# Start-up phase: conditioning (adaLN) projections, their bias path and PSUM banks, and the order and queues of the early loads

A Trainium2 kernel in raw Bass, reviewed for correctness before it was run.

## The reference

~~~python
import math
import jax, jax.numpy as jnp
from jax import lax
import numpy as np
D_MODEL = 1024
BATCH = 1
SEQ = 128
DEPTH = 1
DEC_BATCH = 1
DEC_SEQ = 512
PAST_LEN = 256
GRID_W = 64
N_HEADS = 8
HEAD_DIM = 64
V_HEAD_DIM = 2 * HEAD_DIM
Q_WIDTH = N_HEADS * 2 * HEAD_DIM
ATTN_WIDTH = N_HEADS * V_HEAD_DIM
ROPE_AXIS_DIM = HEAD_DIM // 2
ROPE_BASE = 10000.0
Q_BLOCK = 128
CHUNK = 128
GMLP_WIDTH = D_MODEL
N_GMLP_GROUPS = 8
GMLP_GROUP_DIM = GMLP_WIDTH // N_GMLP_GROUPS
N_EXPERTS = 16
EC_CAPACITY_FACTOR = 2
D_EXPERT = 2048
IN_WIDTH = 2 * Q_WIDTH + ATTN_WIDTH + 2 * GMLP_WIDTH + 2 * D_MODEL
EPS = 1e-6
kernel_name = "hybrid_diffattn_gmlp_ecmoe_prefix_step"
def rms_norm(x, g):
    xf = x.astype(jnp.float32)
    y = xf * lax.rsqrt(jnp.mean(xf * xf, axis=-1, keepdims=True) + EPS)
    return (y * g.astype(jnp.float32)).astype(x.dtype)
def layer_norm(x, g, b):
    xf = x.astype(jnp.float32)
    mu = jnp.mean(xf, axis=-1, keepdims=True)
    var = jnp.mean(jnp.square(xf - mu), axis=-1, keepdims=True)
    y = (xf - mu) * lax.rsqrt(var + EPS)
    return (y * g.astype(jnp.float32) + b.astype(jnp.float32)).astype(x.dtype)
def lambda_init_for(layer):
    return 0.8 - 0.6 * math.exp(-0.3 * layer)
def rope_2d(n_tokens, dtype):
    rows = n_tokens // GRID_W
    row = jnp.broadcast_to(jnp.arange(rows, dtype=jnp.float32)[:, None], (rows, GRID_W)).reshape(-1)
    col = jnp.broadcast_to(jnp.arange(GRID_W, dtype=jnp.float32)[None, :], (rows, GRID_W)).reshape(-1)
    half = ROPE_AXIS_DIM // 2
    inv_freq = ROPE_BASE ** (-jnp.arange(half, dtype=jnp.float32) / half)
    ar = row[:, None] * inv_freq
    ac = col[:, None] * inv_freq
    ang = jnp.concatenate([ar, ar, ac, ac], axis=-1)
    cos = jnp.cos(ang)[:, None, None, :].astype(dtype)
    sin = jnp.sin(ang)[:, None, None, :].astype(dtype)
    return cos, sin
def apply_rope(x, cos, sin):
    x1, x2, x3, x4 = jnp.split(x, 4, axis=-1)
    rot = jnp.concatenate([-x2, x1, -x4, x3], axis=-1)
    return x * cos + rot * sin
def diff_attention(q, k, v, lam):
    B, N = q.shape[0], q.shape[1]
    nb = N // Q_BLOCK
    scale = HEAD_DIM ** -0.5
    kf = k.astype(jnp.float32)
    vf = v.astype(jnp.float32)
    qb = q.reshape(B, nb, Q_BLOCK, N_HEADS, 2, HEAD_DIM).transpose(1, 0, 2, 3, 4, 5)
    def block(qblk):
        s = jnp.einsum('bqhsd,bkhsd->bshqk', qblk.astype(jnp.float32), kf) * scale
        p = jax.nn.softmax(s, axis=-1)
        a = p[:, 0] - lam * p[:, 1]
        return jnp.einsum('bhqk,bkhv->bqhv', a, vf)
    o = lax.map(block, qb)
    return o.transpose(1, 0, 2, 3, 4).reshape(B, N, N_HEADS, V_HEAD_DIM).astype(v.dtype)
def spatial_gating(zu, zv, ln_g, ln_b, w_sp, b_sp):
    B, N, _ = zu.shape
    zu = jax.nn.gelu(zu)
    zv = layer_norm(jax.nn.gelu(zv), ln_g, ln_b)
    zc = zv.reshape(B, N // CHUNK, CHUNK, N_GMLP_GROUPS, GMLP_GROUP_DIM)
    sp = jnp.einsum('gpq,bnqgc->bnpgc', w_sp, zc) + b_sp.T[:, :, None]
    return zu * sp.reshape(B, N, GMLP_WIDTH)
def token_mixer(h, lp, lambda_init, rope, ctx_kv):
    B, N, _ = h.shape
    proj = h @ lp['w_in']
    offs = np.cumsum([Q_WIDTH, Q_WIDTH, ATTN_WIDTH, GMLP_WIDTH, GMLP_WIDTH, D_MODEL]).tolist()
    q, k, v, zu, zv, g_a, g_b = jnp.split(proj, offs, axis=-1)
    q = rms_norm(q.reshape(B, N, N_HEADS, 2, HEAD_DIM), lp['q_norm_g'])
    k = rms_norm(k.reshape(B, N, N_HEADS, 2, HEAD_DIM), lp['k_norm_g'])
    v = v.reshape(B, N, N_HEADS, V_HEAD_DIM)
    if rope is not None:
        cos, sin = rope
        q = apply_rope(q, cos, sin)
        k = apply_rope(k, cos, sin)
    if ctx_kv is not None:
        k_all = jnp.concatenate([ctx_kv[0].astype(k.dtype), k], axis=1)
        v_all = jnp.concatenate([ctx_kv[1].astype(v.dtype), v], axis=1)
    else:
        k_all, v_all = k, v
    f32 = jnp.float32
    lam = (jnp.exp(jnp.sum(lp['lambda_q1'].astype(f32) * lp['lambda_k1'].astype(f32)))
           - jnp.exp(jnp.sum(lp['lambda_q2'].astype(f32) * lp['lambda_k2'].astype(f32)))
           + lambda_init)
    o_a = diff_attention(q, k_all, v_all, lam)
    o_a = (rms_norm(o_a, lp['subln_g']) * (1.0 - lambda_init)).reshape(B, N, ATTN_WIDTH)
    o_b = spatial_gating(zu, zv, lp['gmlp_ln_g'], lp['gmlp_ln_b'], lp['w_spatial'], lp['b_spatial'])
    merged = jax.nn.sigmoid(g_a) * o_a + jax.nn.sigmoid(g_b) * o_b
    return merged @ lp['w_out'], k, v
def expert_choice_moe(h, w_router, w_gate, w_up, w_down):
    B, N, D = h.shape
    cap = max(1, EC_CAPACITY_FACTOR * N // N_EXPERTS)
    aff = jax.nn.softmax((h @ w_router).astype(jnp.float32), axis=-1)
    gates, idx = lax.top_k(aff.transpose(0, 2, 1), cap)
    def one(hb, gb, ib):
        xe = hb[ib]
        hid = jax.nn.silu(jnp.einsum('ecd,edf->ecf', xe, w_gate)) * jnp.einsum('ecd,edf->ecf', xe, w_up)
        ye = jnp.einsum('ecf,efd->ecd', hid, w_down) * gb[..., None].astype(hb.dtype)
        return jnp.zeros_like(hb).at[ib.reshape(-1)].add(ye.reshape(-1, D))
    return jax.vmap(one)(h, gates, idx)
def trunk_layer(x, cond, lp, lambda_init, rope, ctx_kv):
    m = jax.nn.silu(cond) @ lp['w_ada'] + lp['b_ada']
    shift1, scale1, gate1, shift2, scale2, gate2 = jnp.split(m[:, None, :], 6, axis=-1)
    h = rms_norm(x, lp['norm1_g']) * (1.0 + scale1) + shift1
    mix, k, v = token_mixer(h, lp, lambda_init, rope, ctx_kv)
    x = x + gate1 * mix
    h2 = rms_norm(x, lp['norm2_g']) * (1.0 + scale2) + shift2
    x = x + gate2 * expert_choice_moe(h2, lp['w_router'], lp['w_gate_e'], lp['w_up_e'], lp['w_down_e'])
    return x, k, v
def setup_inputs(seed: int = 0) -> dict:
    key = jax.random.key(seed)
    ks = jax.random.split(key, 32)
    f32 = jnp.float32
    nrm = lambda k, shape, s: jax.random.normal(k, shape, f32) * s
    D = D_MODEL
    return {
        'x_prompt': nrm(ks[0], (BATCH, SEQ, D), 1.0),
        'x_sample': nrm(ks[1], (DEC_BATCH, DEC_SEQ, D), 1.0),
        'cache_k': nrm(ks[2], (DEC_BATCH, DEPTH, PAST_LEN, N_HEADS, 2, HEAD_DIM), 1.0),
        'cache_v': nrm(ks[3], (DEC_BATCH, DEPTH, PAST_LEN, N_HEADS, V_HEAD_DIM), 1.0),
        'c': nrm(ks[4], (DEC_BATCH, D), 1.0),
        'c_ctx': nrm(ks[5], (D,), 1.0),
        'w_ada': nrm(ks[6], (DEPTH, D, 6 * D), D ** -0.5),
        'b_ada': nrm(ks[7], (DEPTH, 6 * D), 0.02),
        'norm1_g': 1.0 + nrm(ks[8], (DEPTH, D), 0.02),
        'norm2_g': 1.0 + nrm(ks[9], (DEPTH, D), 0.02),
        'w_in': nrm(ks[10], (DEPTH, D, IN_WIDTH), D ** -0.5),
        'q_norm_g': 1.0 + nrm(ks[11], (DEPTH, HEAD_DIM), 0.02),
        'k_norm_g': 1.0 + nrm(ks[12], (DEPTH, HEAD_DIM), 0.02),
        'lambda_q1': nrm(ks[13], (DEPTH, HEAD_DIM), 0.1),
        'lambda_k1': nrm(ks[14], (DEPTH, HEAD_DIM), 0.1),
        'lambda_q2': nrm(ks[15], (DEPTH, HEAD_DIM), 0.1),
        'lambda_k2': nrm(ks[16], (DEPTH, HEAD_DIM), 0.1),
        'subln_g': 1.0 + nrm(ks[17], (DEPTH, V_HEAD_DIM), 0.02),
        'gmlp_ln_g': 1.0 + nrm(ks[18], (DEPTH, GMLP_WIDTH), 0.02),
        'gmlp_ln_b': nrm(ks[19], (DEPTH, GMLP_WIDTH), 0.02),
        'w_spatial': nrm(ks[20], (DEPTH, N_GMLP_GROUPS, CHUNK, CHUNK), CHUNK ** -0.5),
        'b_spatial': 1.0 + nrm(ks[21], (DEPTH, N_GMLP_GROUPS, CHUNK), 0.02),
        'w_out': nrm(ks[22], (DEPTH, D, D), D ** -0.5),
        'w_router': nrm(ks[23], (DEPTH, D, N_EXPERTS), D ** -0.5),
        'w_gate_e': nrm(ks[24], (DEPTH, N_EXPERTS, D, D_EXPERT), D ** -0.5),
        'w_up_e': nrm(ks[25], (DEPTH, N_EXPERTS, D, D_EXPERT), D ** -0.5),
        'w_down_e': nrm(ks[26], (DEPTH, N_EXPERTS, D_EXPERT, D), D_EXPERT ** -0.5),
    }
def reference(x_prompt, x_sample, cache_k, cache_v, c, c_ctx, w_ada, b_ada, norm1_g, norm2_g, w_in,
              q_norm_g, k_norm_g, lambda_q1, lambda_k1, lambda_q2, lambda_k2, subln_g, gmlp_ln_g,
              gmlp_ln_b, w_spatial, b_spatial, w_out, w_router, w_gate_e, w_up_e, w_down_e):
    rope_lat = rope_2d(x_sample.shape[1], x_sample.dtype)
    cond_ctx = c_ctx[None, :]
    xp, xs = x_prompt, x_sample
    new_k, new_v = [], []
    for l in range(DEPTH):
        lp = {
            'w_ada': w_ada[l], 'b_ada': b_ada[l], 'norm1_g': norm1_g[l], 'norm2_g': norm2_g[l],
            'w_in': w_in[l], 'q_norm_g': q_norm_g[l], 'k_norm_g': k_norm_g[l],
            'lambda_q1': lambda_q1[l], 'lambda_k1': lambda_k1[l],
            'lambda_q2': lambda_q2[l], 'lambda_k2': lambda_k2[l], 'subln_g': subln_g[l],
            'gmlp_ln_g': gmlp_ln_g[l], 'gmlp_ln_b': gmlp_ln_b[l],
            'w_spatial': w_spatial[l], 'b_spatial': b_spatial[l], 'w_out': w_out[l],
            'w_router': w_router[l], 'w_gate_e': w_gate_e[l], 'w_up_e': w_up_e[l], 'w_down_e': w_down_e[l],
        }
        lam_init = lambda_init_for(l)
        xp, kp, vp = trunk_layer(xp, cond_ctx, lp, lam_init, None, None)
        new_k.append(kp)
        new_v.append(vp)
        xs, _, _ = trunk_layer(xs, c, lp, lam_init, rope_lat, (cache_k[:, l], cache_v[:, l]))
    new_cache_k = jnp.stack(new_k, axis=1)
    new_cache_v = jnp.stack(new_v, axis=1)
    return (xp, xs, new_cache_k, new_cache_v)
_drawn_inputs = setup_inputs
def setup_inputs(seed=0):
    import zlib
    import numpy as np
    out = dict(_drawn_inputs(seed))
    spreads = {}
    factors = {'norm1_g': 3.367,
     'norm2_g': 2.952,
     'q_norm_g': 8.0,
     'k_norm_g': 3.112,
     'lambda_q1': 4.781,
     'lambda_k1': 5.044,
     'lambda_q2': 4.768,
     'lambda_k2': 4.994,
     'subln_g': 3.882,
     'gmlp_ln_g': 5.567,
     'gmlp_ln_b': 5.296,
     'b_spatial': 4.607}
    for name, (base, spread) in spreads.items():
        noise = np.random.default_rng([zlib.crc32(name.encode()), seed]).standard_normal(out[name].shape)
        drawn = base * np.exp(spread * noise) if base else spread * noise
        out[name] = __import__('jax').numpy.asarray(drawn.astype(out[name].dtype))
    for name, factor in factors.items():
        out[name] = (out[name] * factor).astype(out[name].dtype)
    return out
~~~

## The kernel before

This version passed the check below.

Parts that the change does not touch are left out, as marked.

~~~python
from contextlib import ExitStack
import numpy as np
import concourse.bass as bass
from concourse import mybir
F32 = mybir.dt.float32
F32R = mybir.dt.float32r
U32 = mybir.dt.uint32
ALU = mybir.AluOpType
ACT = mybir.ActivationFunctionType
AX = mybir.AxisListType
P = 128
D = 1024
KT = D // P
LAT = 512
CTX = 128
NL = LAT // P
NT = NL + CTX // P
TOK = LAT + CTX
PAST = 256
NPAST = PAST // P
H = 8
HD = 64
VD = 128
G = 8
E = 16
FE = 2048
CAP_L = 2 * LAT // E
CAP_C = 2 * CTX // E
CAP = CAP_L + CAP_C
GRID_W = 64
EPS = 1e-6
LAMBDA_INIT = 0.8 - 0.6
CW = 512
CK = 4
NRAW = 3
NRAWX = 3
NRAWE = NRAW + NRAWX
NR = 6
NP = 3
NSPLIT = 4
BLOCKS = ([("ada", a) for a in range(4)]
# ... lines 42 to 44 left out
COLUMN = {"q": 0, "k": 2, "v": 4, "zu": 6, "zv": 8, "ga": 10, "gb": 12}
NB = len(BLOCKS)
FIRST_WO = NB - 2
PRE = 2 * NB
EC = 24
GATES = [4, 5, 10, 11]
VEC = {0: 0, 1: 0, 2: 1, 3: 1, 6: 2, 7: 2, 8: 3, 9: 3}
EXPERT_SLOT = [(PRE + j) % NRAW for j in range(NRAW)] + list(range(NRAW, NRAWE))
RAW_BEFORE = [len(range(s, PRE, NRAW)) for s in range(NRAW)] + [0] * NRAWX
SPATIAL_AFTER = BLOCKS.index(("ada", 8))
# ... lines 55 to 58 left out
AMID_TILE = 1
SPLIT = [n for n in range(PRE) if BLOCKS[n // 2][0] != "ada"]
SPLIT_AT = {n: i for i, n in enumerate(SPLIT)}
NSP = len(SPLIT)
# ... lines 63 to 68 left out
    for b, (kind, j) in enumerate(BLOCKS[:FIRST_WO]):
        if is_in(kind):
            plan += [(b, t, "act") for t in range(NT)]
        if b == SPATIAL_AFTER:
            plan += [("sp", i, "dve") for i in range(2 * NT)]
    return plan
PIECES = piece_plan()
PIECE_AT = {(a, i): n for n, (a, i, _) in enumerate(PIECES)}
RING = 6
H_CHUNK = {2: 0, 4: 1}
def emptied_before(n, who):
    return sum(1 for p in PIECES[:n] if p[2] == who)
STAGED = [(b, t) for b, (kind, _) in enumerate(BLOCKS) if kind in ("v", "ga", "zu", "gb") for t in range(NT)]
STAGE_AT = {s: n for n, s in enumerate(STAGED)}
NSTAGE = 3
def stores_of(n):
    b, t = STAGED[n]
    kind = BLOCKS[b][0]
    return (2 if kind == "v" and t == NL else 1) if kind in ("v", "ga") else 0
# ... lines 88 to 91 left out
NU = H * NT
def unit_keys(u):
    return (0, NPAST + NL) if u % NT < NL else (NPAST + NL, 1)
EARLY_QK = 2
# ... lines 96 to 110 left out
TRANSPOSED = transposed_plan()
# ... lines 112 to 117 left out
SG_STEP = {4 * fb + 2: fb for fb in range(4)}
HID_STEP = {4 * fb + 4: fb for fb in range(4)}
HT_STEP = {4 * fb + 5: fb for fb in range(4)}
HTO_STEP = {4 * fb + 6: fb for fb in range(4)}
YE_STEP = 20
XT_STEP = {17: 0, 18: 1}
XM_STEP = {18: 0, 19: 1}
XH_STEP = {19: 0, 20: 1}
XL_STEP = {21: 0, 22: 1}
AHEAD = NSPLIT - 1
STEPS = [("M", 0), ("M", 1), ("T", 0), ("T", 1), ("M", 2), ("M", 3), ("W", 0, 0), ("W", 0, 1), ("N", 0), ("R", 0), ("T", 2), ("M", 4),
# ... lines 129 to 132 left out
GROUP = [range(NL), range(NL, NT)]
# ... lines 134 to 139 left out
def constants():
# ... lines 141 to 143 left out
    col = np.tile(np.arange(GRID_W, dtype=np.float32), LAT // GRID_W)[:, None] * inv
# ... lines 145 to 159 left out
def trunk_program(nc, A, O_y, O_ys, O_k, O_v):
    def scratch(name, shape):
        return nc.dram_tensor(name, shape, F32, kind="Internal").ap()
# ... lines 163 to 198 left out
    at = [base]
    def place(name, shape, dt=F32, offset=None):
        size = 4 * int(np.prod(shape[1:]))
        o = at[0] if offset is None else offset
# ... lines 203 to 205 left out
        return nc.alloc_sbuf_tensor_at(name, list(shape), dt, offset=o)
    raw = place("raw", [P, NRAW, CK, CW])
    w_hi = place("w_hi", [P, NSPLIT, CK, CW], F32R)
    w_lo = place("w_lo", [P, NSPLIT, CK, CW], F32R)
    MID = at[0]
    h_hi = place("h_hi", [P, KT, TOK], F32R)
    h_lo = place("h_lo", [P, KT, TOK], F32R)
    LOW = at[0]
    ident = place("ident_sb", [P, P])
    cols = place("cols", [P, 40])
    mcol = place("mcol", [P, 4, KT, 2])
    amp1 = place("amp1", [P, KT, 2])
    amp2 = place("amp2", [P, KT, 2])
    var = place("var", [P, 40])
    root = place("root", [P, 40])
    rstd = place("rstd", [P, 40])
    newton = place("newton", [P, 40])
    lam = place("lam", [P, 8])
    w_r = place("w_r", [P, KT, E])
    g_sub = place("g_sub", [P, VD])
    KEEP = at[0]
# ... lines 227 to 236 left out
    wspT = place("wspT", [P, G, P])
    stage = place("stage", [P, NSTAGE, CW])
    WORK = at[0]
    qk_raw = [place(f"qk_raw{i}", [P, NT, CW]) for i in range(2)]
    qk_swp = [place(f"qk_swp{i}", [P, NT, CW]) for i in range(2)]
    qk_sq = place("qk_sq", [P, NT, CW])
    lamv = place("lamv", [P, 4, HD], offset=WORK + 4 * 4 * NT * CW)
    x_in = place("x_in", [P, NT, D], offset=WORK)
    x_junk = place("x_junk", [P, D], offset=WORK + 4 * NT * D)
    rows40 = place("rows40", [40, P], offset=WORK + 4 * NT * D + 4096)
    w_sp = place("w_sp", [P, G, P], offset=WORK + 4 * NT * D + 8192)
    ob = place("ob", [P, NT, D], offset=WORK)
    ln_g = place("ln_g", [P, D], offset=WORK + 4 * NT * D)
    ln_b = place("ln_b", [P, D], offset=WORK + 4 * NT * D + 4096)
    p_0 = place("p_0", [P, NP, PAST + LAT], offset=MID)
    at[0] = MID + 4 * NP * (PAST + LAT)
    p_1 = place("p_1", [P, NP, PAST + LAT])
    aT = place("aT", [P, 2, PAST + LAT])
    qT_hi = place("qT_hi", [P, 2, TOK], F32R)
# ... lines 256 to 314 left out
    bank_all = nc.alloc_psum_tensor("banks", [P, 8, CW], F32)
    def bank(i):
        return bank_all[:, i, :]
    with ctx:
        def sem(name):
            return ctx.enter_context(nc.semaphore(name))
# ... lines 321 to 370 left out
        def _(sp):
            def load(n):
                m = n - NRAW
                if m >= 0 and BLOCKS[m // 2][0] == "ada":
                    sp.wait_ge(ada_done, 2 * BLOCKS[m // 2][1] + m % 2 + 1)
                elif m >= 0:
                    sp.wait_ge(lo_done, SPLIT_AT[m] + 1)
                src = chunk_source(n) if n < PRE else expert_source(0, n - PRE)
                sp.dma_start(raw[:, n % NRAW], src).then_inc(raw_in[n % NRAW], 16)
            for i, name in enumerate(["c", "c_ctx", "norm1_g", "norm2_g"]):
                v = A[name]
                flat = v.rearrange("(k p) -> k p", p=P) if len(v.shape) == 1 else v.rearrange("z (k p) -> (z k) p", p=P)
                sp.dma_start(rows40[8 * i:8 * i + 8, :], flat).then_inc(rows_in, 16)
            sp.dma_start(rows40[32:40, :], A["b_spatial"].rearrange("z g p -> (z g) p")).then_inc(rows_in, 16)
            sp.dma_start(ident[:, :], A["ident"]).then_inc(rows_in, 16)
            load(0)
            load(1)
            sp.dma_start(x_in[:, 0:NL, :], x_l).then_inc(x_load, 16)
            sp.dma_start(x_in[:, NL:NT, :], x_c).then_inc(x_load, 16)
            sp.dma_start(hilo[:, :], A["hilo"]).then_inc(const_in, 16)
            sp.dma_start(pick[:, :, :].rearrange("p a b -> p (a b)"), A["pick"]).then_inc(const_in, 16)
            sp.dma_start(b12[:, :], A["b_ada"].rearrange("z (a n) -> (z a) n", n=CW)).then_inc(const_in, 16)
            load(2)
            for i, name in enumerate(["q_norm_g", "k_norm_g"]):
                sp.dma_start(tab[:, i, :, :, :].rearrange("p a t d -> p (a t d)"), A["rope"]).then_inc(lam_in, 16)
                sp.dma_start(gain[:, i, :], A[name].broadcast_to([P, HD])).then_inc(lam_in, 16)
            for i, name in enumerate(["lambda_q1", "lambda_k1", "lambda_q2", "lambda_k2"]):
                sp.dma_start(lamv[:, i, :], A[name].broadcast_to([P, HD])).then_inc(lam_in, 16)
            sp.dma_start(g_sub[:, :], A["subln_g"].broadcast_to([P, VD])).then_inc(lam_in, 16)
            sp.dma_start(w_sp[:, :, :], A["w_spatial"].rearrange("z g p q -> p (z g) q")).then_inc(wsp_in, 16)
            sp.dma_start(w_r[:, :, :], A["w_router"].rearrange("z (k p) e -> p (z k) e", p=P)).then_inc(wr_in, 16)
            def load_head(h):
                p = h % 2
                if h >= 2:
                    sp.wait_ge(pv_done, NT * (h - 1))
                c = slice(h * P, h * P + P)
                sp.dma_start(q_h[p][:, :, :], tiles(q_d)[:, :, c]).then_inc(qkv_in[p], 16)
                sp.dma_start(k_h[p][:, 0:NPAST], ck[:, :, h, :]).then_inc(qkv_in[p], 16)
                sp.dma_start(k_h[p][:, NPAST:], tiles(k_d)[:, :, c]).then_inc(qkv_in[p], 16)
                sp.dma_start(v_h[p][:, 0:NPAST], cv[:, :, h, :]).then_inc(qkv_in[p], 16)
# ... lines 411 to 429 left out
            sp.wait_ge(grow_out[1], 32)
            sp.wait_ge(conv_ready, 12)
            sp.wait_ge(piece_done, len(PIECES))
            sp.wait_ge(stage_mul, multiplied(len(STAGED) - 1))
            load_gates(0)
            load_head(1)
# ... lines 436 to 442 left out
            for i in range(2):
                sp.dma_start(gate1[:, i, :], gate_d[i, 0:1, :].broadcast_to([P, D])).then_inc(gate1_in, 16)
            for t in range(NT):
                sp.wait_ge(merged, t + 1)
# ... lines 447 to 453 left out
            for i in range(NRAW, NRAWE):
                sp.dma_start(raw_slot(i), expert_source(0, i)).then_inc(raw_in[i], 16)
            sp.dma_start(gate2[0:CAP_L, :], gate_d[0, 1:2, :].broadcast_to([CAP_L, D])).then_inc(gate2_in, 16)
            sp.dma_start(gate2[CAP_L:CAP, :], gate_d[1, 1:2, :].broadcast_to([CAP_C, D])).then_inc(gate2_in, 16)
            def expert_loads(e, last):
                for i in range(EC):
# ... lines 460 to 473 left out
        def _(act):
            def hi(n):
                act.wait_ge(raw_in[n % NRAW], raw_count(n))
                slot = split_slot(n) if n < PRE else (n - PRE) % NSPLIT
                before = split_before(n) if n < PRE else SPLIT[n - PRE - NSPLIT]
                if before is not None:
                    wait_read(act, before)
                nc.scalar.activation(w_hi[:, slot], raw[:, n % NRAW], ACT.Copy).then_inc(hi_done, 1)
            def ahead(b):
                hi(2 * b + 2)
                hi(2 * b + 3)
            def take_root(n, width, c=0):
                act.wait_ge(var_ready, n + 1)
                nc.scalar.activation(root[:, c:c + width], var[:, c:c + width], ACT.Sqrt).then_inc(root_done, 1)
            act.wait_ge(cols_ready, 1)
            nc.scalar.activation(cond[:, :, 0:2], cols[:, 0:16].rearrange("p (a k) -> p k a", k=KT), ACT.Silu).then_inc(cond_ready, 1)
            act.wait_ge(x_load, 32)
            for t in range(NT):
                if t >= 1:
                    act.wait_ge(ssum_ready, t)
                nc.scalar.activation(x_junk[:, :], x_in[:, t, :], ACT.Square, accum_out=newton[:, t:t + 1]).then_inc(ssum_ready, 1)
            take_root(0, NT)
            roots = [1]
            qk_pending = []
            for b in range(FIRST_WO):
                kind, j = BLOCKS[b]
# ... lines 500 to 503 left out
                    nc.scalar.activation(lam[:, 2:4], lam[:, 0:2], ACT.Exp).then_inc(lam_exps, 1)
                if qk_pending:
                    take_root(roots[0], 8 * NT)
                    roots[0] += 1
                    qk_pending.clear()
                if kind == "ga" and j == 0:
                    take_root(roots[0], NT)
                    roots[0] += 1
                if kind == "ada":
                    act.wait_ge(ada_done, 2 * j + 2)
                    if j >= 2:
                        act.wait_ge(conv_done, j - 1)
                    nc.scalar.activation(m4[:, j % 2, :], bank(6), ACT.Copy).then_inc(m4_ready, 1)
                    if j == 3:
                        for p in range(2 * NT):
                            act.wait_ge(piece_out_dve, p + 1)
                            src = stage[:, p % NSTAGE, :]
                            if p < KT:
                                out = h_hi[:, p, 0:LAT]
                            else:
                                k0 = 4 * (p - KT)
                                out = h_hi[:, k0:k0 + 4, LAT:TOK]
                                src = src.rearrange("p (k t) -> p k t", k=4)
                            nc.scalar.activation(out, src, ACT.Copy).then_inc(h_hi_ready, 1)
                            if p in H_CHUNK:
                                hi(2 * b + 2 + H_CHUNK[p])
# ... lines 530 to 563 left out
            def copy_out(want):
                while seen[0] < want:
# ... lines 566 to 569 left out
                    if what == "a":
                        if which >= 2 and first == 0:
                            act.wait_ge(pv_done, which - 1)
                        out = aT[:, which % 2, first * P:(first + k) * P]
                        nc.scalar.activation(out, ps[:, 0:k * P], ACT.Copy).then_inc(tr_emptied["a"], 1)
                    else:
                        for out, _, src in qk_parts(which, first, ps):
# ... lines 577 to 579 left out
            def output(u):
# ... lines 581 to 584 left out
                ps, scale = bank(6 + u % 2)[:, 0:P], rinv[:, u % NR, 0:1]
                nc.scalar.activation(o_t[:, t, h * P:(h + 1) * P], ps, ACT.Copy, scale=scale).then_inc(o_ready, 1)
                nc.scalar.activation(sq_junk[:, u % 2, :], ps, ACT.Square, scale=scale,
                                     accum_out=var[:, t * H + h:t * H + h + 1]).then_inc(osq_ready, 1)
# ... lines 589 to 614 left out
            for what, t, *half in STEPS:
                if what == "T":
                    for half in range(2):
                        n = P2.index(("T", t, half))
                        act.wait_ge(p2_done, n + 1)
                        nc.scalar.activation(m_hi[:, t, 4 * half:4 * half + 4, :], bank(n % RING).rearrange("p (k t) -> p k t", k=4),
                                             ACT.Copy).then_inc(mhi_ready, 1)
                elif what == "N":
                    act.wait_ge(x2_ready, t + 1)
# ... lines 624 to 636 left out
            def tokens_hi(e, half, behind):
# ... lines 638 to 640 left out
                c = slice(half * 4 * CAP, (half + 1) * 4 * CAP)
                nc.scalar.activation(xe_hi[:, c], xm[:, c], ACT.Copy).then_inc(xeh_done, 1)
            tokens_hi(0, 0, None)
            tokens_hi(0, 1, None)
            def expert(e, first, last):
                for i in range(EC):
# ... lines 647 to 654 left out
                    if fb is not None:
                        act.wait_ge(ht_done, e * 4 + (fb + 1))
                        nc.scalar.activation(hT_hi[:, 4 * fb:4 * fb + 4, :], bank(6)[:, 0:4 * CAP].rearrange("p (k c) -> p k c", k=4),
                                             ACT.Copy).then_inc(hth_ready, 1)
                    if i in XH_STEP and not last:
                        tokens_hi(e + 1, XH_STEP[i], e * EC + 16)
                    if not (last and j >= EC):
# ... lines 662 to 665 left out
                        else:
                            act.wait_ge(chunk_read, e * EC + (j - NSPLIT + 1))
                        nc.scalar.activation(w_hi[:, j % NSPLIT], raw_slot(slot), ACT.Copy).then_inc(hi_done, 1)
            expert(0, True, False)
            with act.Fori(1, E - 1) as e:
# ... lines 671 to 673 left out
        def _(dve):
# ... lines 675 to 679 left out
            def lo(n):
                dve.wait_ge(hi_done, SPLIT_AT[n] + 1 if n < PRE else NSP + n - PRE + 1)
                slot = split_slot(n) if n < PRE else (n - PRE) % NSPLIT
                nc.vector.tensor_tensor(w_lo[:, slot], raw[:, n % NRAW], w_hi[:, slot], ALU.subtract).then_inc(lo_done, 1)
            def ahead(b):
                lo(2 * b + 2)
# ... lines 686 to 689 left out
            def finish_root(width, signal=None, c=0):
# ... lines 691 to 696 left out
                link(nc.vector.tensor_scalar(t, t, -0.5, 1.5, ALU.mult, ALU.add))
                last = nc.vector.tensor_tensor(r, r, t, ALU.mult)
                if signal is None:
                    link(last)
                else:
                    last.then_inc(signal[0], 1)
                    dve.wait_ge(*signal)
            link(nc.vector.memset(cond[:, :, :], 0.0))
            dve.wait_ge(rowsT_done, 1)
            nc.vector.tensor_copy(cols[:, :], bank(7)[:, 0:40]).then_inc(cols_ready, 1)
            dve.wait_ge(ssum_ready, NT)
            ask_root(nc.vector.tensor_scalar(var[:, 0:NT], newton[:, 0:NT], 1.0 / D, EPS, ALU.mult, ALU.add))
            dve.wait_ge(var_ready, 1)
            finish_root(NT)
            for t in range(NT):
                nc.vector.tensor_scalar(x_in[:, t, :], x_in[:, t, :], rstd[:, t:t + 1], None, ALU.mult).then_inc(xn_ready, 1)
            def conv(a):
                dve.wait_ge(conv_done, a + 1)
                if a in GATES:
                    g = GATES.index(a)
                    if g >= 2:
                        dve.wait_ge(grow_out[g % 2], 16)
                    nc.vector.tensor_copy(grow[:, g % 2, :], bank(7)[0:2, :]).then_inc(conv_ready, 1)
                else:
                    nc.vector.tensor_copy(mcol[:, VEC[a], 4 * (a % 2):4 * (a % 2) + 4, :].rearrange("p k c -> p (k c)"),
                                          bank(7)[:, 0:8]).then_inc(conv_ready, 1)
                dve.wait_ge(conv_ready, a + 1)
            def amplitude(out, vec, first):
                g = cols[:, first:first + KT].unsqueeze(2).broadcast_to([P, KT, 2])
                link(nc.vector.scalar_tensor_tensor(out=out[:, :, :], in0=mcol[:, vec, :, :], scalar=1.0, in1=g,
                                                    op0=ALU.add, op1=ALU.mult))
            def modulated(out, ps, k, n, amp, shift):
                v = ps.rearrange("p (k t) -> p k t", k=n)
                o = out.rearrange("p (k t) -> p k t", k=n)
                link(nc.vector.tensor_tensor(o, v, amp.unsqueeze(2).broadcast_to([P, n, P]), ALU.mult))
# ... lines 732 to 734 left out
            def qk_first():
                n = pending[0]
                dve.wait_ge(piece_out_act, emptied_before(PIECE_AT[n, NT - 1] + 1, "act"))
                nc.vector.tensor_reduce(var[:, 0:8 * NT], qk_sq[:, :, :].rearrange("p t (s d) -> p (t s) d", d=HD), axis=AX.X,
                                        op=ALU.add).then_inc(sq_free, 1)
                dve.wait_ge(sq_free, i_qk[0] + 1)
                nc.vector.tensor_scalar(var[:, 0:8 * NT], var[:, 0:8 * NT], 1.0 / HD, EPS, ALU.mult, ALU.add).then_inc(var_ready, 1)
            def qk_rest():
                i = i_qk[0]
# ... lines 744 to 752 left out
                dve.wait_ge(swp_ready, i + 1)
                nc.vector.tensor_tensor(qk_raw[i % 2][:, :, :], qk_raw[i % 2][:, :, :], qk_swp[i % 2][:, :, :], ALU.add).then_inc(qk_ready, 1)
                i_qk[0] += 1
                pending.clear()
            for b in range(FIRST_WO):
# ... lines 758 to 764 left out
                if kind == "ada" and b < 4:
                    if j >= 1:
                        conv(j - 1)
                    if j == 3:
                        conv(3)
                        amplitude(amp1, 1, 16)
                        for p in range(2 * NT):
# ... lines 772 to 781 left out
                            if p in H_CHUNK:
                                lo(2 * b + 2 + H_CHUNK[p])
                        dve.wait_ge(lam_in, 16 * 9)
                        for i in range(2):
                            link(nc.vector.tensor_tensor(lamv[:, 2 * i, :], lamv[:, 2 * i, :], lamv[:, 2 * i + 1, :], ALU.mult))
                        nc.vector.tensor_reduce(lam[:, 0:2], lamv[:, :, :].rearrange("p (a b) d -> p a b d", b=2)[:, :, 0, :], axis=AX.X,
                                                op=ALU.add).then_inc(lam_sums, 1)
                        for i in range(2):
                            dve.wait_ge(wspT_done, i + 1)
                            nc.vector.tensor_copy(wspT[:, 4 * i:4 * i + 4, :].rearrange("p g q -> p (g q)"), bank(6)[:, :]).then_inc(wspT_ready, 1)
                    continue
                if b == 4:
                    for i in range(2):
                        for c in range(2):
                            g = gain[:, i, :].rearrange("p (a s c) -> p a s c", s=2, c=HD // 4)
                            g = g[:, :, ::-1, :] if c else g
                            for t in range(NT):
                                v = tab[:, i, c, t, :].rearrange("p (a s c) -> p a s c", s=2, c=HD // 4)
                                nc.vector.tensor_tensor(v, v, g, ALU.mult)
                    nc.vector.tensor_scalar(g_sub[:, :], g_sub[:, :], 1.0 - LAMBDA_INIT, None, ALU.mult).then_inc(tab_ready, 1)
                    dve.wait_ge(tab_ready, 1)
                if b == 5:
# ... lines 804 to 808 left out
                if kind == "ga" and j == 0:
                    for t in range(NT):
                        last = nc.vector.bn_aggr(mv[:, t, :], bstat[:, t, :, :].rearrange("p a s -> p (a s)"))
                    link(last)
                    nc.vector.tensor_scalar(var[:, 0:NT], mv[:, :, 1], EPS, None, ALU.add).then_inc(var_ready, 1)
                    dve.wait_ge(var_ready, rooted[0] + 1)
                    finish_root(NT)
# ... lines 816 to 837 left out
                if b == SPATIAL_AFTER:
                    for i in range(2 * NT):
# ... lines 840 to 843 left out
                        bias = cols[:, 32 + 4 * half:36 + 4 * half].unsqueeze(2).broadcast_to([P, 4, P])
                        nc.vector.tensor_tensor(w, bank(n % RING).rearrange("p (g c) -> p g c", c=P), bias, ALU.add).then_inc(piece_out_dve, 1)
                    dve.wait_ge(piece_out_dve, emptied_before(PIECE_AT["sp", 2 * NT - 1] + 1, "dve"))
            amplitude(amp2, 3, 24)
            def combine(u):
# ... lines 849 to 855 left out
                nc.vector.scalar_tensor_tensor(out=p_0[:, p, 0:nk], in0=p_1[:, p, 0:nk], scalar=rin[:, 1:2], in1=p_0[:, p, 0:nk],
                                               op0=ALU.mult, op1=ALU.add).then_inc(a_done, 1)
            def qk_low(h, first, last):
                for i in range(first, last):
# ... lines 860 to 870 left out
            for u in range(NU):
                nk = unit_keys(u)[1] * P
                for s in range(2):
# ... lines 874 to 876 left out
                    link(nc.vector.tensor_reduce(nb, src, axis=AX.X, op=ALU.max))
                    nc.vector.tensor_scalar(nb, nb, -HD ** -0.5, None, ALU.mult).then_inc(max_done[s], 1)
                if before_head(u, 1):
                    qk_low(u // NT + 1, EARLY_QK, 3)
# ... lines 881 to 888 left out
            dve.wait_ge(osq_ready, NU)
            nc.vector.tensor_scalar(var[:, 0:H * NT], var[:, 0:H * NT], 1.0 / VD, EPS, ALU.mult, ALU.add).then_inc(var_ready, 1)
            dve.wait_ge(var_ready, rooted[0] + 1)
            finish_root(H * NT)
# ... lines 893 to 897 left out
            for what, t, *half in STEPS:
# ... lines 899 to 923 left out
                elif what == "N":
                    dve.wait_ge(x2_sq, t + 1)
                    nc.vector.tensor_scalar(var[:, t:t + 1], newton[:, 8 + t:9 + t], 1.0 / D, EPS, ALU.mult, ALU.add).then_inc(var_ready, 1)
                elif what == "R":
                    dve.wait_ge(var_ready, rooted[0] + 1)
# ... lines 929 to 933 left out
                elif what == "X":
                    if t == 0:
                        dve.wait_ge(wr_in, 16)
                    if t >= 2:
                        dve.wait_ge(p2_done, P2.index(("L", t - 2, 0)) + 1)
# ... lines 939 to 951 left out
                elif what == "A":
# ... lines 953 to 955 left out
                    link(nc.vector.reciprocal(rst[:, g, 3:4], rst[:, g, 1:2]))
                    nc.vector.tensor_tensor(lg[:, g, :], lg[:, g, :], rst[:, g, 3:4].broadcast_to([P, n, E]), ALU.mult).then_inc(aff_ready, 1)
                    nc.vector.tensor_copy(affT[:, group[0] * P:(group[-1] + 1) * P], next_piece()[0:E, 0:n * P]).then_inc(p2_emptied, 1)
                    dve.wait_ge(p2_emptied, n2[0])
# ... lines 960 to 971 left out
            link(nc.vector.tensor_copy(idx_f[:, :], idx_u[:, :]))
            nc.vector.tensor_scalar(idx_f[:, CAP_L:CAP], idx_f[:, CAP_L:CAP], float(LAT), None, ALU.add).then_inc(idx_ready, 1)
            n = n2[0]
            dve.wait_ge(p2_done, n + 1)
# ... lines 976 to 992 left out
            def tokens_modulated(e, half):
# ... lines 994 to 997 left out
                dve.wait_ge(xm_done, e * 2 + (half + 1))
                nc.vector.tensor_tensor(xm[:, c], xm[:, c], shift_x[:, k, :].rearrange("p k c -> p (k c)"), ALU.add).then_inc(xs_done, 1)
            def tokens_lo(e, half):
                dve.wait_ge(xeh_done, e * 2 + (half + 1))
# ... lines 1002 to 1044 left out
                                                ALU.subtract).then_inc(lo_done, 1)
            expert(0, True, False)
            expert(1, False, False)
            with dve.Fori(2, E - 1) as e:
                expert(e, False, False)
            expert(E - 1, False, True)
            gated_output(E - 1, 1, False)
        @block.gpsimd
        def _(pool):
            for p in range(2 * NT):
                pool.wait_ge(h_hi_ready, p + 1)
                src = stage[:, p % NSTAGE, :]
                if p < KT:
                    h, l = h_hi[:, p, 0:LAT], h_lo[:, p, 0:LAT]
                else:
                    k0 = 4 * (p - KT)
                    h, l = h_hi[:, k0:k0 + 4, LAT:TOK], h_lo[:, k0:k0 + 4, LAT:TOK]
                    src = src.rearrange("p (k t) -> p k t", k=4)
                nc.gpsimd.tensor_tensor(l, src, h, ALU.subtract).then_inc(h_ready, 1)
            def swapped_part(i):
# ... lines 1065 to 1068 left out
                v = w[:, :, :].rearrange("p t (s d) -> p (t s) d", d=HD)
                nc.gpsimd.tensor_tensor(v, v, rstd[:, 0:8 * NT].unsqueeze(2).broadcast_to([P, 8 * NT, HD]), ALU.mult).then_inc(pool_self, 1)
                pool.wait_ge(pool_self, i + 1)
                s = tab[:, 1 if i < 2 else 0, 1]
# ... lines 1073 to 1076 left out
            def gate_store(g):
                a = GATES[g]
                pool.wait_ge(conv_ready, a + 1)
                pool.dma_start(gate_d[:, g // 2, (g % 2) * CW:(g % 2 + 1) * CW], grow[:, g % 2, :]).then_inc(grow_out[g % 2], 16)
            def qk_store(which):
# ... lines 1082 to 1089 left out
            for b in range(5, FIRST_WO):
# ... lines 1091 to 1097 left out
                if (kind, j) == ("v", 1):
                    pool.wait_ge(sq_free, 4)
                    pool.wait_ge(qk_out[0], 48)
                    pool.wait_ge(qk_out[1], 48)
                    pool.dma_start(ln_g[:, :], A["gmlp_ln_g"].broadcast_to([P, D])).then_inc(ln_in, 16)
                    pool.dma_start(ln_b[:, :], A["gmlp_ln_b"].broadcast_to([P, D])).then_inc(ln_in, 16)
                if kind in ("v", "ga"):
                    for t in range(NT):
                        if kind == "ga" and j == 0:
                            pool.wait_ge(zn_pre, t + 1)
                            nc.gpsimd.tensor_tensor(ob[:, t, :], ob[:, t, :], ln_b[:, :], ALU.add).then_inc(zn_ready, 1)
                        n = STAGE_AT[b, t]
                        pool.wait_ge(piece_out_act, emptied_before(PIECE_AT[b, t] + 1, "act"))
# ... lines 1111 to 1114 left out
            def gates(h):
                pool.wait_ge(sa_in[h % 2], 16 * (h // 2 + 1))
                w = sa_h[:, h % 2]
                nc.gpsimd.tensor_tensor(w, w, g_sub[:, :].unsqueeze(1).broadcast_to([P, NT, VD]), ALU.mult).then_inc(sag_ready, 1)
            gates(0)
            for u in range(NU):
# ... lines 1121 to 1129 left out
            for out, src in ((amp_x, amp2[:, :, :]), (shift_x, mcol[:, 2, :, :])):
                nc.gpsimd.tensor_copy(out[:, :, 0:CAP_L], src[:, :, 0:1].broadcast_to([P, KT, CAP_L])).then_inc(ampx_ready, 1)
                nc.gpsimd.tensor_copy(out[:, :, CAP_L:CAP], src[:, :, 1:2].broadcast_to([P, KT, CAP_C])).then_inc(ampx_ready, 1)
            def gather(e):
                if e >= 1:
                    pool.wait_ge(xt_done, 2 * e)
                pool.indirect_dma_start(xg[:, :], None, xn_d, bass.IndirectOffsetOnAxis(ap=idx_g[:, e:e + 1], axis=0)).then_inc(xg_in, 16)
            def scatter(e, half):
# ... lines 1138 to 1141 left out
                pool.indirect_dma_start(y_half[0], bass.IndirectOffsetOnAxis(ap=idx_l[half][:, e:e + 1], axis=0), yeg[0:CAP_L, c], None,
                                        compute_op=ALU.add).then_inc(y_added[half], 16)
                pool.indirect_dma_start(y_half[1], bass.IndirectOffsetOnAxis(ap=idx_c[half][:, e:e + 1], axis=0), yeg[CAP_L:CAP, c], None,
                                        compute_op=ALU.add).then_inc(y_added[half], 16)
            pool.wait_ge(xn_out[0], 16 * 3)
            pool.wait_ge(xn_out[1], 16 * 2)
# ... lines 1148 to 1159 left out
        def _(pe):
            def split3(ps, hi, lo, wh, wl, first, last):
                nc.tensor.matmul(ps, hi, wh, start=first, stop=False)
                nc.tensor.matmul(ps, lo, wh, start=False, stop=False)
                return nc.tensor.matmul(ps, hi, wl, start=False, stop=last)
            def piece(n):
                if n >= RING:
                    who = PIECES[n - RING][2]
                    pe.wait_ge(piece_out_act if who == "act" else piece_out_dve, emptied_before(n - RING + 1, who))
                return bank(n % RING)
            def ada(a, b):
                if a >= 1:
                    pe.wait_ge(m4_ready, a)
                for n in (2 * b, 2 * b + 1):
                    pe.wait_ge(raw_in[n % NRAW], raw_count(n))
                    for k in range(CK):
                        last = nc.tensor.matmul(bank(6)[32 * k:32 * k + 32, :], cond[:, (n % 2) * CK + k, :], raw[:, n % NRAW, k, :],
                                                start=(n % 2 == 0), stop=(n % 2 == 1))
                    last.then_inc(ada_done, 1)
            def conv(a):
                pe.wait_ge(m4_ready, a + 1)
                if a >= 1:
                    pe.wait_ge(conv_ready, a)
                if a in GATES:
                    nc.tensor.matmul(bank(7)[0:2, :], hilo[:, :], m4[:, a % 2, :], start=True, stop=False)
                    last = nc.tensor.matmul(bank(7)[0:2, :], pick[0:12, a, :], b12[:, :], start=False, stop=True)
                else:
                    for k in range(4):
                        out = bank(7)[:, 2 * k:2 * k + 2]
                        nc.tensor.matmul(out, m4[:, a % 2, k * P:(k + 1) * P], hilo[:, :], start=True, stop=False)
                        last = nc.tensor.matmul(out, b12[:, k * P:(k + 1) * P], pick[0:12, a, :], start=False, stop=True)
                last.then_inc(conv_done, 1)
            def token_pieces(lo_, hi_):
                for p in range(lo_, hi_):
                    ps = piece(p)
                    for i in range(4):
                        t, k = (i, p) if p < KT else (NL, 4 * (p - KT) + i)
                        last = nc.tensor.transpose(ps[:, i * P:(i + 1) * P], x_in[:, t, k * P:(k + 1) * P], ident[:, :])
                    last.then_inc(piece_done, 1)
            pe.wait_ge(rows_in, 96)
            nc.tensor.transpose(bank(7)[:, 0:40], rows40[:, :], ident[0:40, 0:40]).then_inc(rowsT_done, 1)
            pe.wait_ge(cond_ready, 1)
            ada(0, 0)
            ada(1, 1)
            pe.wait_ge(const_in, 48)
            conv(0)
            pe.wait_ge(xn_ready, NT)
            token_pieces(0, 3)
            ada(2, 2)
            conv(1)
            token_pieces(3, 6)
            ada(3, 3)
            conv(2)
            conv(3)
            token_pieces(6, 2 * NT)
            def spatial_transposes(i):
                if i == 0:
                    pe.wait_ge(m4_ready, 4)
                    pe.wait_ge(wsp_in, 16)
                else:
                    pe.wait_ge(wspT_ready, 1)
                for g in range(4):
                    last = nc.tensor.transpose(bank(6)[:, g * P:(g + 1) * P], w_sp[:, 4 * i + g, :], ident[:, :])
                last.then_inc(wspT_done, 1)
            spatial_transposes(0)
            for b in range(4, FIRST_WO):
# ... lines 1226 to 1249 left out
                if b == SPATIAL_AFTER:
                    for i in range(2 * NT):
# ... lines 1252 to 1257 left out
                        last.then_inc(piece_done, 1)
            pe.wait_ge(piece_out_act, emptied_before(len(PIECES), "act"))
            pe.wait_ge(piece_out_dve, emptied_before(len(PIECES), "dve"))
            pe.wait_ge(conv_ready, 12)
            done = [0]
            def transposes(want):
# ... lines 1264 to 1370 left out
            pe.wait_ge(idx_ready, 1)
            nc.tensor.transpose(piece2()[0:CAP, 0:E], idx_f[:, :], ident[0:E, 0:E]).then_inc(p2_done, 1)
            nc.tensor.transpose(piece2()[0:CAP_C, 0:E], idx_f[:, CAP_L:CAP], ident[0:E, 0:E]).then_inc(p2_done, 1)
            nc.tensor.transpose(piece2()[0:CAP, 0:E], gate_v[:, :], ident[0:E, 0:E]).then_inc(p2_done, 1)
            def token_transposes(e, half):
                pe.wait_ge(xg_in, e * 16 + 16)
# ... lines 1377 to 1426 left out
_INS = ["x_prompt", "x_sample", "cache_k", "cache_v", "c", "c_ctx", "w_ada", "b_ada", "norm1_g", "norm2_g", "w_in",
        "q_norm_g", "k_norm_g", "lambda_q1", "lambda_k1", "lambda_q2", "lambda_k2", "subln_g", "gmlp_ln_g",
        "gmlp_ln_b", "w_spatial", "b_spatial", "w_out", "w_router", "w_gate_e", "w_up_e", "w_down_e"]
_OUTS = [(1, CTX, D), (1, LAT, D), (1, 1, CTX, H, 2, HD), (1, 1, CTX, H, VD)]
def kernel(**inputs):
# ... lines 1432 to 1438 left out
    aps = {name[3:]: nc.dram_tensor(name, a.shape, _mybir.dt.from_np(a.dtype), kind="ExternalInput").ap()
           for name, a in arrays.items()}
    outs = [nc.dram_tensor(f"out_{i}", shape, F32, kind="ExternalOutput").ap() for i, shape in enumerate(_OUTS)]
# ... lines 1442 to 1445 left out
~~~

## The change

The change shortens the start of the kernel. The first four conditioning projections each get their own PSUM bank, so the tensor engine need not wait for the scalar engine to empty bank 6 between them. The bias `b_ada` is loaded as 48 extra rows, turned into columns by the existing transpose, and added by the vector engine while it evacuates the result. That removes one matmul from each pair, except for the gates. Loads not needed at once (lambda vectors, rope tables, spatial and router weights) move to the gpsimd queue, held back by `ada_done`, so the first weight chunks and the activations come in sooner.

~~~diff
--- before.py
+++ after.py
@@ -74,8 +74,10 @@
     return plan
 PIECES = piece_plan()
 PIECE_AT = {(a, i): n for n, (a, i, _) in enumerate(PIECES)}
 RING = 6
+NROWS = 40 + 6 * KT
+ADA_BANK = {0: 6, 1: 5, 2: 4, 3: 3}
 H_CHUNK = {2: 0, 4: 1}
 def emptied_before(n, who):
     return sum(1 for p in PIECES[:n] if p[2] == who)
 STAGED = [(b, t) for b, (kind, _) in enumerate(BLOCKS) if kind in ("v", "ga", "zu", "gb") for t in range(NT)]
@@ -211,9 +213,9 @@
     h_hi = place("h_hi", [P, KT, TOK], F32R)
     h_lo = place("h_lo", [P, KT, TOK], F32R)
     LOW = at[0]
     ident = place("ident_sb", [P, P])
-    cols = place("cols", [P, 40])
+    cols = place("cols", [P, NROWS])
     mcol = place("mcol", [P, 4, KT, 2])
     amp1 = place("amp1", [P, KT, 2])
     amp2 = place("amp2", [P, KT, 2])
     var = place("var", [P, 40])
@@ -242,9 +244,9 @@
     qk_sq = place("qk_sq", [P, NT, CW])
     lamv = place("lamv", [P, 4, HD], offset=WORK + 4 * 4 * NT * CW)
     x_in = place("x_in", [P, NT, D], offset=WORK)
     x_junk = place("x_junk", [P, D], offset=WORK + 4 * NT * D)
-    rows40 = place("rows40", [40, P], offset=WORK + 4 * NT * D + 4096)
+    rows = place("rows", [NROWS, P], offset=WORK + 4 * NT * D + 4096)
     w_sp = place("w_sp", [P, G, P], offset=WORK + 4 * NT * D + 8192)
     ob = place("ob", [P, NT, D], offset=WORK)
     ln_g = place("ln_g", [P, D], offset=WORK + 4 * NT * D)
     ln_b = place("ln_b", [P, D], offset=WORK + 4 * NT * D + 4096)
@@ -379,27 +381,20 @@
                 sp.dma_start(raw[:, n % NRAW], src).then_inc(raw_in[n % NRAW], 16)
             for i, name in enumerate(["c", "c_ctx", "norm1_g", "norm2_g"]):
                 v = A[name]
                 flat = v.rearrange("(k p) -> k p", p=P) if len(v.shape) == 1 else v.rearrange("z (k p) -> (z k) p", p=P)
-                sp.dma_start(rows40[8 * i:8 * i + 8, :], flat).then_inc(rows_in, 16)
-            sp.dma_start(rows40[32:40, :], A["b_spatial"].rearrange("z g p -> (z g) p")).then_inc(rows_in, 16)
+                sp.dma_start(rows[8 * i:8 * i + 8, :], flat).then_inc(rows_in, 16)
+            sp.dma_start(rows[32:40, :], A["b_spatial"].rearrange("z g p -> (z g) p")).then_inc(rows_in, 16)
+            sp.dma_start(rows[40:NROWS, :], A["b_ada"].rearrange("z (k p) -> (z k) p", p=P)).then_inc(rows_in, 16)
             sp.dma_start(ident[:, :], A["ident"]).then_inc(rows_in, 16)
             load(0)
             load(1)
             sp.dma_start(x_in[:, 0:NL, :], x_l).then_inc(x_load, 16)
+            load(2)
             sp.dma_start(x_in[:, NL:NT, :], x_c).then_inc(x_load, 16)
             sp.dma_start(hilo[:, :], A["hilo"]).then_inc(const_in, 16)
             sp.dma_start(pick[:, :, :].rearrange("p a b -> p (a b)"), A["pick"]).then_inc(const_in, 16)
             sp.dma_start(b12[:, :], A["b_ada"].rearrange("z (a n) -> (z a) n", n=CW)).then_inc(const_in, 16)
-            load(2)
-            for i, name in enumerate(["q_norm_g", "k_norm_g"]):
-                sp.dma_start(tab[:, i, :, :, :].rearrange("p a t d -> p (a t d)"), A["rope"]).then_inc(lam_in, 16)
-                sp.dma_start(gain[:, i, :], A[name].broadcast_to([P, HD])).then_inc(lam_in, 16)
-            for i, name in enumerate(["lambda_q1", "lambda_k1", "lambda_q2", "lambda_k2"]):
-                sp.dma_start(lamv[:, i, :], A[name].broadcast_to([P, HD])).then_inc(lam_in, 16)
-            sp.dma_start(g_sub[:, :], A["subln_g"].broadcast_to([P, VD])).then_inc(lam_in, 16)
-            sp.dma_start(w_sp[:, :, :], A["w_spatial"].rearrange("z g p q -> p (z g) q")).then_inc(wsp_in, 16)
-            sp.dma_start(w_r[:, :, :], A["w_router"].rearrange("z (k p) e -> p (z k) e", p=P)).then_inc(wr_in, 16)
             def load_head(h):
                 p = h % 2
                 if h >= 2:
                     sp.wait_ge(pv_done, NT * (h - 1))
@@ -486,8 +481,14 @@
                 act.wait_ge(var_ready, n + 1)
                 nc.scalar.activation(root[:, c:c + width], var[:, c:c + width], ACT.Sqrt).then_inc(root_done, 1)
             act.wait_ge(cols_ready, 1)
             nc.scalar.activation(cond[:, :, 0:2], cols[:, 0:16].rearrange("p (a k) -> p k a", k=KT), ACT.Silu).then_inc(cond_ready, 1)
+            def take_ada(j):
+                act.wait_ge(ada_done, 2 * j + 2)
+                if j >= 2:
+                    act.wait_ge(conv_done, j - 1)
+                nc.scalar.activation(m4[:, j % 2, :], bank(ADA_BANK.get(j, 6)), ACT.Copy).then_inc(m4_ready, 1)
+            take_ada(0)
             act.wait_ge(x_load, 32)
             for t in range(NT):
                 if t >= 1:
                     act.wait_ge(ssum_ready, t)
@@ -509,12 +510,10 @@
                 if kind == "ga" and j == 0:
                     take_root(roots[0], NT)
                     roots[0] += 1
                 if kind == "ada":
-                    act.wait_ge(ada_done, 2 * j + 2)
-                    if j >= 2:
-                        act.wait_ge(conv_done, j - 1)
-                    nc.scalar.activation(m4[:, j % 2, :], bank(6), ACT.Copy).then_inc(m4_ready, 1)
+                    if j >= 1:
+                        take_ada(j)
                     if j == 3:
                         for p in range(2 * NT):
                             act.wait_ge(piece_out_dve, p + 1)
                             src = stage[:, p % NSTAGE, :]
@@ -702,9 +701,9 @@
                     last.then_inc(signal[0], 1)
                     dve.wait_ge(*signal)
             link(nc.vector.memset(cond[:, :, :], 0.0))
             dve.wait_ge(rowsT_done, 1)
-            nc.vector.tensor_copy(cols[:, :], bank(7)[:, 0:40]).then_inc(cols_ready, 1)
+            nc.vector.tensor_copy(cols[:, :], bank(7)[:, 0:NROWS]).then_inc(cols_ready, 1)
             dve.wait_ge(ssum_ready, NT)
             ask_root(nc.vector.tensor_scalar(var[:, 0:NT], newton[:, 0:NT], 1.0 / D, EPS, ALU.mult, ALU.add))
             dve.wait_ge(var_ready, 1)
             finish_root(NT)
@@ -717,10 +716,11 @@
                     if g >= 2:
                         dve.wait_ge(grow_out[g % 2], 16)
                     nc.vector.tensor_copy(grow[:, g % 2, :], bank(7)[0:2, :]).then_inc(conv_ready, 1)
                 else:
-                    nc.vector.tensor_copy(mcol[:, VEC[a], 4 * (a % 2):4 * (a % 2) + 4, :].rearrange("p k c -> p (k c)"),
-                                          bank(7)[:, 0:8]).then_inc(conv_ready, 1)
+                    bias = cols[:, 40 + 4 * a:44 + 4 * a].unsqueeze(2).broadcast_to([P, 4, 2])
+                    nc.vector.tensor_tensor(mcol[:, VEC[a], 4 * (a % 2):4 * (a % 2) + 4, :], bank(7)[:, 0:8].rearrange("p (k c) -> p k c", c=2),
+                                            bias, ALU.add).then_inc(conv_ready, 1)
                 dve.wait_ge(conv_ready, a + 1)
             def amplitude(out, vec, first):
                 g = cols[:, first:first + KT].unsqueeze(2).broadcast_to([P, KT, 2])
                 link(nc.vector.scalar_tensor_tensor(out=out[:, :, :], in0=mcol[:, vec, :, :], scalar=1.0, in1=g,
@@ -1050,8 +1050,18 @@
             expert(E - 1, False, True)
             gated_output(E - 1, 1, False)
         @block.gpsimd
         def _(pool):
+            pool.wait_ge(ada_done, 3)
+            for i, name in enumerate(["lambda_q1", "lambda_k1", "lambda_q2", "lambda_k2"]):
+                pool.dma_start(lamv[:, i, :], A[name].broadcast_to([P, HD])).then_inc(lam_in, 16)
+            pool.dma_start(g_sub[:, :], A["subln_g"].broadcast_to([P, VD])).then_inc(lam_in, 16)
+            pool.dma_start(w_sp[:, :, :], A["w_spatial"].rearrange("z g p q -> p (z g) q")).then_inc(wsp_in, 16)
+            pool.wait_ge(ada_done, 6)
+            for i, name in enumerate(["q_norm_g", "k_norm_g"]):
+                pool.dma_start(tab[:, i, :, :, :].rearrange("p a t d -> p (a t d)"), A["rope"]).then_inc(lam_in, 16)
+                pool.dma_start(gain[:, i, :], A[name].broadcast_to([P, HD])).then_inc(lam_in, 16)
+            pool.dma_start(w_r[:, :, :], A["w_router"].rearrange("z (k p) e -> p (z k) e", p=P)).then_inc(wr_in, 16)
             for p in range(2 * NT):
                 pool.wait_ge(h_hi_ready, p + 1)
                 src = stage[:, p % NSTAGE, :]
                 if p < KT:
@@ -1167,14 +1177,15 @@
                     who = PIECES[n - RING][2]
                     pe.wait_ge(piece_out_act if who == "act" else piece_out_dve, emptied_before(n - RING + 1, who))
                 return bank(n % RING)
             def ada(a, b):
-                if a >= 1:
+                if a >= len(ADA_BANK):
                     pe.wait_ge(m4_ready, a)
+                out = bank(ADA_BANK.get(a, 6))
                 for n in (2 * b, 2 * b + 1):
                     pe.wait_ge(raw_in[n % NRAW], raw_count(n))
                     for k in range(CK):
-                        last = nc.tensor.matmul(bank(6)[32 * k:32 * k + 32, :], cond[:, (n % 2) * CK + k, :], raw[:, n % NRAW, k, :],
+                        last = nc.tensor.matmul(out[32 * k:32 * k + 32, :], cond[:, (n % 2) * CK + k, :], raw[:, n % NRAW, k, :],
                                                 start=(n % 2 == 0), stop=(n % 2 == 1))
                     last.then_inc(ada_done, 1)
             def conv(a):
                 pe.wait_ge(m4_ready, a + 1)
@@ -1184,35 +1195,32 @@
                     nc.tensor.matmul(bank(7)[0:2, :], hilo[:, :], m4[:, a % 2, :], start=True, stop=False)
                     last = nc.tensor.matmul(bank(7)[0:2, :], pick[0:12, a, :], b12[:, :], start=False, stop=True)
                 else:
                     for k in range(4):
-                        out = bank(7)[:, 2 * k:2 * k + 2]
-                        nc.tensor.matmul(out, m4[:, a % 2, k * P:(k + 1) * P], hilo[:, :], start=True, stop=False)
-                        last = nc.tensor.matmul(out, b12[:, k * P:(k + 1) * P], pick[0:12, a, :], start=False, stop=True)
+                        last = nc.tensor.matmul(bank(7)[:, 2 * k:2 * k + 2], m4[:, a % 2, k * P:(k + 1) * P], hilo[:, :], start=True, stop=True)
                 last.then_inc(conv_done, 1)
             def token_pieces(lo_, hi_):
                 for p in range(lo_, hi_):
                     ps = piece(p)
                     for i in range(4):
                         t, k = (i, p) if p < KT else (NL, 4 * (p - KT) + i)
                         last = nc.tensor.transpose(ps[:, i * P:(i + 1) * P], x_in[:, t, k * P:(k + 1) * P], ident[:, :])
                     last.then_inc(piece_done, 1)
-            pe.wait_ge(rows_in, 96)
-            nc.tensor.transpose(bank(7)[:, 0:40], rows40[:, :], ident[0:40, 0:40]).then_inc(rowsT_done, 1)
+            pe.wait_ge(rows_in, 112)
+            nc.tensor.transpose(bank(7)[:, 0:NROWS], rows[:, :], ident[0:NROWS, 0:NROWS]).then_inc(rowsT_done, 1)
             pe.wait_ge(cond_ready, 1)
             ada(0, 0)
             ada(1, 1)
             pe.wait_ge(const_in, 48)
             conv(0)
+            ada(2, 2)
             pe.wait_ge(xn_ready, NT)
             token_pieces(0, 3)
-            ada(2, 2)
             conv(1)
-            token_pieces(3, 6)
             ada(3, 3)
             conv(2)
             conv(3)
-            token_pieces(6, 2 * NT)
+            token_pieces(3, 2 * NT)
             def spatial_transposes(i):
                 if i == 0:
                     pe.wait_ge(m4_ready, 4)
                     pe.wait_ge(wsp_in, 16)
~~~

## The check

The check is the build for the chip, then a run in the instruction-level simulator with its race detector on. The run must end, and the outputs must be finite and agree with the reference within bounds. The ways it can end:

A. it passes
B. a data race: two accesses to the same memory (SBUF, PSUM or DRAM) that nothing orders, a PSUM bank conflict among them
C. a semaphore race: a wait that different increments can meet, or an increment or clear that is not ordered with a wait and can change what the wait sees
D. deadlock or hang: instructions wait on each other for ever, whether the build finds the cycle, the simulator stops, or the run times out
E. NaN or inf turns up in an output or on the way
F. wrong values: finite, but they differ from the reference by more than the check allows
G. a read of memory that was never written or still holds another tile's data, or an access out of bounds
H. the build refuses the kernel: no space, an operand or instruction that the hardware rules do not allow, or a check of the builder such as low-precision accumulation
I. the chip stops the program with an error

## The review, before the run

**PSUM banks 3, 4 and 5, now shared by projections and token pieces.** This is the riskiest part. `ADA_BANK` puts projections 0 to 3 in banks 6, 5, 4 and 3, and pieces use `bank(n % RING)`, banks 0 to 5.
- PE order is ada 0, ada 1, conv 0, ada 2, pieces 0–2 (banks 0–2), conv 1, ada 3, conv 2, conv 3, pieces 3–9.
- Piece 3 reuses bank 3, piece 4 bank 4 and piece 5 bank 5. Before them, `conv(3)` executes `pe.wait_ge(m4_ready, a + 1)`, which is 4, so ACT has finished all four `take_ada` reads.
- Pieces 6–9 keep their `piece_out_dve` wait.
- While ACT reads bank 5, 4 or 3, PE writes only other banks. From a = 4 on, `a >= len(ADA_BANK)` restores the old wait on bank 6.
- The first spatial transposes into bank 6 still wait for `m4_ready` 4.

**Bank 7.** The row transpose is read by DVE into `cols`. PE comes back to bank 7 only through `cols_ready`, `cond_ready`, ada and `m4_ready`. Later convs wait for `conv_ready`. The four matmuls per conv are now single closed groups on disjoint columns. A later `start=True` clears bits but not data, as the Trainium skill's PSUM page says, and nothing accumulates afterwards.

**m4 double buffer.** `take_ada(2)` waits for `conv_done` 1 and `take_ada(3)` for 2, as before. Moving `take_ada(0)` ahead of the squares needs only `ada_done` 2, which does not depend on `x_load`.

**Deadlock walk.**
- Loads 3 to 7 need `ada_done` 1 to 5. Each value is reached before PE needs that chunk.
- conv 0 needs `m4_ready` 1. `xn_ready` needs the squares and the root, neither of which waits on conv.
- conv 1 needs `conv_ready` 1, which DVE gives after xn. conv 3 needs `take_ada(3)`, `ada_done` 8 and `conv_done` 2, all reached by then.
- DVE reads piece 0 only after conv 3, and PE reaches conv 3 before piece 6 waits on DVE.
- Pool waits for `ada_done` 3 and 6, then enters the `h_lo` loop. Neither wait depends on Pool's own work.

**Semaphore counts.**
- `rows_in`: four vectors, b_spatial, b_ada and ident make 7 × 16 = 112, matching the wait.
- `lam_in`: 4 lambdas, g_sub and 2 × (tab, gain) make 9 × 16 = 144, matching `16 * 9`.
- `wsp_in` and `wr_in` get 16 each; `x_load` 32; `const_in` 48. The multi-DMA waits shown ask for the full total, so completion order does not matter.

**Bias indexing.** `b_ada` gives 6144/128 = 48 rows, and 40 + 48 = 88 = `NROWS`. Projection a covers rows 40+4a to 43+4a, so `cols[p, 40+4a+k]` is `b_ada[512a+128k+p]`. That matches `m4[..., k*P:(k+1)*P]` and mcol index `4*(a%2)+k`. Non-gate a stops at 9, column 79. Both conditions get the same bias, as with `pick`. Gates keep the b12 path.

**Same-engine read of cols.** DVE writes `cols`, then waits for `ssum_ready`, which ACT raises only after its `cols_ready` wait. The new read is ordered.

**Overlays.** `rows` takes 512 bytes at WORK+24576, clear of `x_junk` (ends there) and `w_sp` (WORK+28672). `lamv` and `w_sp` now land later, but their readers wait for the DMA semaphores, and writers of the overlaid qk buffers come after those readers.

**Operands.** The transpose is [88,128] to [128,88] with an 88×88 identity. The DVE add has one PSUM input and fp32 output. Broadcast copies on the gpsimd queue have precedent in `ln_g`, plain ones in `gate_store`.

**Numerics.** One fp32 add replaces one fp32 matmul accumulation; the difference is rounding only.

**Least trust.** `cols` grows by 192 bytes per partition and shifts every buffer placed sequentially after it. The visible buffers plus a guess for the hidden ones come near 208 KiB, so a build refusal for space is the one suspicion the shown lines do not fully close.

Chances: A 86%, B 3%, C 1%, D 2%, E 0.5%, F 2%, G 1%, H 4%, I 0.5%.

Forecast: A

## The result

The version passed the check. It also gave the right result on a Trainium2 chip.

## Which parts matter

Each of these was run through the same check:

- the change without its part at lines 393 to 516 (from `load(2)`) of the kernel before: failed with a data race ("RaceCondition: Single-core race (core 0) / WRITE(raw_49) without proper synchronization with prior op WRITE(raw_49) that updates raw_in2 to 16, but this WRITE only waited on raw_in2 >= 0. Both are SDMA packets (numbered per (queue, engine) ring, over the whole run, in the order their producers registered them): prior is packets on HWDGE queue of SP (qSPDynamicHW) engines 0,1,2,3,4,5,6,7,8,9,10,11,12,13,14,15 (#10 on engine 0); current is packets on HWDGE queue of SP (qSPDynamicHW) engines 0,1,2,3,4,5,6,7,8,9,10,11,12,13,14,15 (#15 on engine 0): same ring")
- the change without its part at lines 706 to 1054 (from `nc.vector.tensor_copy(cols[:, :], bank(7)[:, 0:40]).then_inc(cols_read`) of the kernel before: was refused by the build ("AssertionError: tensor_copy free size mismatch: AP[0] has 88 elements per partition, AP[1] has 40 elements per partition /   line 1439, in kernel: trunk_program(nc, aps, *outs) /   line 672, in trunk_program: @block.vector")

## Why

The check passed, so the accesses it watches were ordered in that run. What follows says by which line.

**Banks 3, 4 and 5.** Projections 1, 2 and 3 use them through `ADA_BANK`, and token pieces 3, 4 and 5 use them through `bank(n % RING)`. On the tensor engine the code order is ada 2, `token_pieces(0, 3)`, conv 1, ada 3, conv 2, conv 3, `token_pieces(3, 2 * NT)`. `conv(3)` begins with `pe.wait_ge(m4_ready, a + 1)`, which is 4. ACT raises that value only when `take_ada(3)` has read its bank, and the three earlier reads precede it in ACT's order. So piece 3 finds bank 3 free.

A small slip would be to keep the old `token_pieces(3, 6)` between conv 1 and ada 3. Conv 1 proves only `m4_ready` 2, so piece 4 could write bank 4 while ACT still reads projection 2. Projection 3 would also overwrite piece 3 in bank 3, because DVE takes pieces only after its `conv(3)`. This was not run.

**The `m4` buffer.** `take_ada(0)` moves ahead of the squares, and `if j >= 1` keeps the loop from taking it again. Without that guard `m4_ready` would run one ahead, and conv 1 could pass its wait before projection 1 was copied (not run).

**Chunk 2.** `load(2)` moves ahead of the `x_c` load, and the old call goes away. For n = 2, `m` is −1, so `load` waits for nothing. The run with the part from the old `load(2)` on left out shows the cost of keeping both: a data race between two writes, the second having "only waited on raw_in2 >= 0".

The packet numbers fit that reading. Seven row and identity loads, two chunks and `x_l` make ten DMAs before the new call, numbered 0 to 9. The new call is then #10. After it come `x_c`, `hilo`, `pick` and `b12`, and the old call is #15. This assumes one number per DMA on engine 0.

**The width of `cols`.** `cols` has `NROWS` = 40 + 48 = 88 columns. The run without the DVE and gpsimd parts kept the 40-column copy, and the build refused it: "AP[0] has 88 elements per partition, AP[1] has 40". The placement and the copy must therefore change together.

**The bias.** Row 40+4a+k of `rows` holds `b_ada` from 512a+128k. After the transpose, column 40+4a+k meets output column pair k of conv a. The add broadcasts it to both conditions. Using 40+a in place of 40+4a would give finite but wrong values (not run).

**Counts.** `rows_in` gets 7 × 16 = 112, as PE awaits. `lam_in` gets 9 × 16 = 144 from the gpsimd queue, as DVE awaits.

**Not settled.** Each partial run stopped at its first fault, so neither tests the ACT order, the new bias add or the gpsimd waits separately. `lamv` and `w_sp` share space with the qk buffers. Some lines ordering the later writers are left out, and there the pass is the main evidence.

## On a chip

The result above states that this version also gave the right result on a Trainium2 chip, so little is left open beyond whether later runs repeat it. The Trainium skill's PSUM page says hardware does not arbitrate two engines on one bank and quadrant but raises an error. The new sharing of banks 3, 4 and 5 between projections and pieces rests on the `m4_ready` waits in the code, which do not depend on timing.

## The review in hindsight

The forecast was right. The deciding step was the walk through PE order to "`conv(3)` executes `pe.wait_ge(m4_ready, a + 1)`, which is 4", which closes the only new sharing of banks between projections and pieces.

There is one real gap. The review counted `rows_in`, `lam_in`, `wsp_in`, `wr_in`, `x_load` and `const_in`, but never `raw_in`, and did not say that the moved `load(2)` needs the old call removed. The partial run raced exactly there. The diff shows both the added and the removed call, so the check was a matter of reading those two lines.

The place named as least trusted, space in SBUF, turned out safe. It rested on an estimate for placements that are left out, and the review said so.

## What to carry to other kernels

When a load is moved earlier, check that the old call is gone: a second load into the same slot with no wait between them is a race, even if both bring the same bytes. When a tile is widened, follow it to every copy that fills it, because the build compares the element counts of a `tensor_copy`. When two uses come to share PSUM banks, find the semaphore value that proves the last read of the first use, and check that a wait for it stands before the first write of the second in the writing engine's code order.
